# A change to a kernel

A Trainium2 kernel in Tile. Each change is traced through the code before it is run; then its result is given, and at the end why.

## The inputs

From the reference program:

~~~python
D_MODEL = 1024
BATCH = 1
SEQ = 1024
DEPTH = 2
DEC_BATCH = 1
DEC_SEQ = 64
PAST_LEN = 2048
CHUNK = 64
N_A = DEPTH // 2
N_B = DEPTH - N_A
EPS = 1e-6
D_INNER = 2 * D_MODEL
SSM_HEAD_DIM = 64
SSM_HEADS = D_INNER // SSM_HEAD_DIM
SSM_GROUPS = 4
HEADS_PER_GROUP = SSM_HEADS // SSM_GROUPS
SSM_STATE = 128
CONV_W = 4
CONV_DIM = D_INNER + 2 * SSM_GROUPS * SSM_STATE
IN_PROJ = D_INNER + CONV_DIM + SSM_HEADS
ATT_HEAD_DIM = 64
ATT_HEADS = D_MODEL // ATT_HEAD_DIM
ATT_DIM = ATT_HEADS * ATT_HEAD_DIM
BAND_CHUNKS = 8
BAND_PAST = BAND_CHUNKS * CHUNK
REL_CLIP = 256
FFN_HIDDEN = ((8 * D_MODEL + 3 * 256 - 1) // (3 * 256)) * 256
kernel_name = 'hybrid_ssd_chunkband_stream_step'
_drawn_inputs = setup_inputs
def setup_inputs(seed: int = 0) -> dict:
    key = jax.random.key(seed)
    ks = jax.random.split(key, 24)
    f32 = jnp.float32
    def nrm(k, shape, scale):
        return scale * jax.random.normal(k, shape, f32)
    cache_rows = min(BAND_PAST, PAST_LEN)
    dt0 = jnp.exp(jax.random.uniform(ks[10], (N_A, SSM_HEADS), f32, math.log(1e-3), math.log(1e-1)))
    dt_bias = dt0 + jnp.log(-jnp.expm1(-dt0))
    A_log = jnp.log(jax.random.uniform(ks[11], (N_A, SSM_HEADS), f32, 1.0, 16.0))
    return {
        'x_prompt': nrm(ks[0], (BATCH, SEQ, D_MODEL), 1.0),
        'x_sample': nrm(ks[1], (DEC_BATCH, DEC_SEQ, D_MODEL), 1.0),
        'state_ssm': nrm(ks[2], (N_A, DEC_BATCH, SSM_HEADS, SSM_HEAD_DIM, SSM_STATE), 0.5),
        'state_conv': nrm(ks[3], (N_A, DEC_BATCH, CONV_W - 1, CONV_DIM), 1.0),
        'cache_k': nrm(ks[4], (DEC_BATCH, cache_rows, ATT_HEADS, ATT_HEAD_DIM), 1.0),
        'cache_v': nrm(ks[5], (DEC_BATCH, cache_rows, ATT_HEADS, ATT_HEAD_DIM), 1.0),
        'norm_w': 1.0 + nrm(ks[6], (DEPTH, 4, D_MODEL), 0.05),
        'ssm_w_in': nrm(ks[7], (N_A, D_MODEL, IN_PROJ), D_MODEL ** -0.5),
        'ssm_conv_w': nrm(ks[8], (N_A, CONV_W, CONV_DIM), CONV_W ** -0.5),
        'ssm_conv_b': nrm(ks[9], (N_A, CONV_DIM), 0.02),
        'ssm_dt_bias': dt_bias,
        'ssm_A_log': A_log,
        'ssm_D': 1.0 + nrm(ks[12], (N_A, SSM_HEADS), 0.1),
        'ssm_norm_w': 1.0 + nrm(ks[13], (N_A, D_INNER), 0.05),
        'ssm_w_out': nrm(ks[14], (N_A, D_INNER, D_MODEL), D_INNER ** -0.5),
        'kv_norm_w': 1.0 + nrm(ks[15], (D_MODEL,), 0.05),
        'w_kv': nrm(ks[16], (D_MODEL, 2 * ATT_DIM), D_MODEL ** -0.5),
        'attn_w_q': nrm(ks[17], (N_B, D_MODEL, ATT_DIM), D_MODEL ** -0.5),
        'attn_rel_bias': nrm(ks[18], (N_B, ATT_HEADS, 2 * REL_CLIP + 1), 0.3),
        'attn_w_o': nrm(ks[19], (N_B, ATT_DIM, D_MODEL), ATT_DIM ** -0.5),
        'ffn_w_in': nrm(ks[20], (DEPTH, D_MODEL, 2 * FFN_HIDDEN), D_MODEL ** -0.5),
        'ffn_w_out': nrm(ks[21], (DEPTH, FFN_HIDDEN, D_MODEL), FFN_HIDDEN ** -0.5),
    }
def setup_inputs(seed=0):
    import zlib
    import numpy as np
    out = dict(_drawn_inputs(seed))
    spreads = {}
    factors = {}
    for name, (base, spread) in spreads.items():
        noise = np.random.default_rng([zlib.crc32(name.encode()), seed]).standard_normal(out[name].shape)
        drawn = base * np.exp(spread * noise) if base else spread * noise
        out[name] = __import__('jax').numpy.asarray(drawn.astype(out[name].dtype))
    for name, factor in factors.items():
        out[name] = (out[name] * factor).astype(out[name].dtype)
    return out
~~~

## The kernel

This version passes the check below. Parts that the changes do not touch are left out, as marked.

~~~python
from contextlib import ExitStack
import concourse.bass as bass
import concourse.tile as tile
from concourse import mybir
from concourse.masks import make_identity
from concourse._compat import with_exitstack
F32 = mybir.dt.float32
F32R = mybir.dt.float32r
I32 = mybir.dt.int32
AF = mybir.ActivationFunctionType
ALU = mybir.AluOpType
PSUM = bass.MemoryType.PSUM
DRAM = bass.MemoryType.DRAM
P = 128
D = 1024
KD = D // P
TP = 1024
TS = 64
T = TP + TS
# ... lines 20 to 23 left out
NCH = 9
CHL = [128] * 8 + [64]
HEADS = 32
# ... lines 27 to 37 left out
SSD_GAP, SSD_D = 4.4, 6.5
# ... lines 39 to 48 left out
KBUF = 5
# ... lines 50 to 53 left out
BIG, TOP = 1e30, 3e38
# ... lines 55 to 70 left out
class Stream:
# ... lines 72 to 74 left out
    def spawn(self, gen, delay=0.0):
        self.tasks.append([self.t + delay, None, gen])
# ... lines 77 to 107 left out
    def __init__(self, pool, tag, bufs, shape, dtype=F32):
        self.pool, self.tag, self.bufs, self.shape, self.dtype = pool, tag, bufs, shape, dtype
# ... lines 110 to 168 left out
class Weights:
# ... lines 170 to 212 left out
    def pair(self, it):
        r0, r1 = it["raw"]
        b11, b21, b12, b22 = r0[:, :512], r0[:, 512:], r1[:, :512], r1[:, 512:]
        if "T" not in it:
            if not self.tt.free(2):
                return False
            ta, tb = it["T"] = self.tt.get(), self.tt.get()
            g = self.nc.gpsimd.tensor_tensor
            g(ta[:, 512:], b22, b12, op=ALU.subtract)
            g(tb[:, :512], b12, b11, op=ALU.subtract)
            return True
        ta, tb = it["T"]
# ... lines 225 to 234 left out
        if "sums" not in it:
            v = self.nc.vector.tensor_tensor
            with self.tc.high_priority(self.pri):
                v(ta[:, :512], ta[:, 512:], b11, op=ALU.add)
                v(tb[:, 512:], b21, ta[:, :512], op=ALU.subtract)
# ... lines 240 to 253 left out
    def part(self, it, key, ring, v, eng=None):
# ... lines 255 to 259 left out
        if it.get("acc"):
            with self.tc.high_priority(self.pri):
                self.nc.scalar.copy(h, v)
                self.nc.scalar.activation(lo, h, AF.Copy, scale=-1.0)
# ... lines 264 to 266 left out
        with self.tc.high_priority(self.pri):
            self.nc.scalar.copy(h, v)
            (eng or self.eng or self.nc.vector).tensor_tensor(lo, v, h, op=ALU.subtract)
        it[key] = h, lo
    def scaled(self, it, r):
        self.used.append(self.hl)
        t = self.hl.get()
        for k in range(KD):
            sl, c = slice(k * P, (k + 1) * P), it["kscale"][:, k:k + 1]
            self.nc.scalar.activation(t[:, 0, sl], r[:, sl], AF.Copy, scale=c)
        for k in range(KD):
            sl, c = slice(k * P, (k + 1) * P), it["kscale"][:, k:k + 1]
            self.nc.vector.scalar_tensor_tensor(t[:, 1, sl], r[:, sl], c, t[:, 0, sl], op0=ALU.mult, op1=ALU.subtract)
# ... lines 280 to 297 left out
):
    nc = tc.nc
    V, A, G, PE = nc.vector, nc.scalar, nc.gpsimd, nc.tensor
    ctx.enter_context(tc.manual_schedule(engines={mybir.EngineType.PE}))
    st = Stream()
    def pool(es, name, bufs=1, **kw):
        return es.enter_context(tc.tile_pool(reuse_waits="tile", name=name, bufs=bufs, **kw))
    cp = pool(ctx, "cp")
    dr = ctx.enter_context(tc.tile_pool(name="dr", bufs=1, space=DRAM))
# ... lines 307 to 309 left out
    pmm = pool(ctx, "pmm", 2, space=PSUM)
    pax = pool(ctx, "pax", 2, space=PSUM)
    ident = cp.tile([P, P], F32, name="ident")
    make_identity(nc, ident)
    ones = cp.tile([P, P], F32, name="ones")
    G.memset(ones, 1.0)
    pcs = cp.tile([P, NPC], F32, name="pcs")
    A.activation(ones[:, 0:1], ones[:, 0:1], AF.Square)
    idle = pax.tile([P, 512], F32, tag="ax", name="idle")
    for _ in range(17):
        PE.matmul(idle[:, :P], ones, ones, start=True, stop=True)
    rst = cp.tile([P, NCH, NG], F32, name="rst")
    x1d = dr.tile([P, KD, T], F32, name="x1d")
# ... lines 323 to 328 stand in the diff
    yTv = yT_o.rearrange("(t p) n -> p t n", p=P)
    R = Ring(rp, "r", NR, [P, 1152])
    RX = Ring(None, "rx", 0, [P, 1024])
    W = Weights(
        nc, Ring(wp, "raw", RAWB, [P, 1024]), Ring(wp, "hl", HLB, [P, 2, 1024], F32R),
        Ring(None, "half", 0, [P, 2, 512], F32R), Ring(None, "tt", 0, [P, 1024]),
    )
# ... lines 336 to 350 left out
    def passes(ps, w, rhs, ks, n, parts=2, first=True, last=True):
# ... lines 352 to 354 left out
        for i, (kw, k) in enumerate(ks):
            h_, l_ = h[:, kw * P:(kw + 1) * P], v[:, kw * P:(kw + 1) * P]
            xh, xl = rhs(k)
            PE.matmul(ps[:, :n], h_, xh, start=(first and i == 0), stop=False)
            PE.matmul(ps[:, :n], h_, xl, start=False, stop=False)
            PE.matmul(ps[:, :n], l_, xh, start=False, stop=(last and i == nk - 1))
# ... lines 361 to 363 left out
    def unit(w, u, n, evac, parts=2, pl=None):
        ps_ = mm("mm") if pl is None else pl.tile([P, 512], F32, tag="mm", name="mmx")
# ... lines 366 to 368 left out
    def ssum_start(n):
        t = nsb.tile([P, 384], F32, tag="ssum", bufs=3, name="ssum")
        if n % P:
            G.memset(t[:, n:], 0.0)
        return t
    def add_sq(ssum, src, n, first, eng=None):
        if first:
            A.activation(ssum[:, :n], src, AF.Square)
        else:
            q = nsb.tile([P, 384], F32, tag="sq", bufs=2, name="sq")
            A.activation(q[:, :n], src, AF.Square)
            (eng or G).tensor_tensor(ssum[:, :n], ssum[:, :n], q[:, :n], op=ALU.add)
    def rstd(ssum, inv, r, nb, more=None):
        sp = ax("nst")
        if more is None:
            for i in range(nb):
                PE.transpose(sp[:, i * P:(i + 1) * P], ssum[:, i * P:(i + 1) * P], ident)
        else:
            for j, t in enumerate((ssum, more)):
                for i in range(nb):
                    c = 4 * j + i
                    PE.matmul(sp[:, c:c + 1], t[:, i * P:(i + 1) * P], ones[:, 0:1], start=True, stop=True)
# ... lines 391 to 407 left out
    def bcast(r, a, n, rb=None):
        bp = ax("nbp")
        for i in range((a + n + P - 1) // P):
            PE.transpose(bp[:, i * P:(i + 1) * P], r[:, i:i + 1].to_broadcast([P, P]), ident)
        if rb is None:
            rb = nsb.tile([P, 384], F32, tag="rb", bufs=1, name="rb")
        A.activation(rb[:, :n], bp[:, a:a + n], AF.Copy, scale=RL)
# ... lines 415 to 423 left out
    def apply_split(src, rb, wcol, n, dh, dl, eng=0):
        f = nsb.tile([P, 384], F32, tag="sq", bufs=2, name="uf")
        if eng:
            G.tensor_tensor(f[:, :n], src, rb, op=ALU.mult)
            A.activation(dh, f[:, :n], AF.Copy, scale=wcol)
            V.scalar_tensor_tensor(dl, f[:, :n], wcol, dh, op0=ALU.mult, op1=ALU.subtract)
        else:
            V.scalar_tensor_tensor(f[:, :n], src, wcol, rb, op0=ALU.mult, op1=ALU.mult)
            A.copy(dh, f[:, :n])
            V.tensor_tensor(dl, f[:, :n], dh, op=ALU.subtract)
# ... lines 434 to 442 left out
    for g in range(NG):
        if g:
            order.append((("B", g), ("C", g)))
# ... lines 446 to 453 left out
    for grp in order:
        W.plan(*[dict(src=[w_in[{"B": 32, "C": 36, "x": 16, "z": 0}[kd_] + i]]) for kd_, i in grp])
# ... lines 456 to 462 left out
    def build_y():
        for q, half in ((0, 0), (1, 0), (0, 1), (1, 1), (2, 0), (3, 0), (2, 1), (3, 1)):
# ... lines 465 to 467 left out
            for kh in range(2):
# ... lines 469 to 473 left out
                with tc.high_priority(BYP[q]):
                    for k in range(4):
# ... lines 476 to 478 left out
                        A.copy(h[:, k, :], t_)
                        V.tensor_tensor(l_[:, k, :], t_, h[:, k, :], op=ALU.subtract)
# ... lines 481 to 483 left out
    def project(qs, uq, y, src, after=None, early=None, pl=None):
        ss = {}
        for mg in MGS:
            ws = early if early and mg is MGS[0] else [W.get() for _ in mg]
            for q in qs:
                n = QS[q][1]
                st.wait_for(lambda: q in uq)
                for m, w_ in zip(mg, ws):
                    ym = y[q][m // 4][:, m % 4, :]
                    def ev(ps):
                        with tc.high_priority(HIP):
                            if src is None:
                                A.copy(ym, ps[:, :n])
                            else:
                                V.tensor_tensor(ym, src[q][m // 4][:, m % 4, :], ps[:, :n], op=ALU.add)
                    if not (ws is early and q == qs[0]):
                        unit(w_, uq[q], n, ev, pl=pl)
# ... lines 501 to 504 left out
                    if q == qs[-1]:
                        W.put()
                if mg is MGS[-1]:
                    R.put(4)
                    if src is not None and src is not y:
                        R.put(2)
# ... lines 511 to 541 stand in the diff
        def fl(t):
# ... lines 543 to 549 stand in the diff
        dtw = [sb2.tile([P, 4, 64], F32R, tag="Bn", bufs=4, name="dtw") for _ in range(2)]
        def table_task():
            ps = ax("dtn")
            for c in range(NCH):
                PE.matmul(ps[:, c * 32:(c + 1) * 32], dtT[c // 3][:64, (c % 3) * P:(c % 3 + 1) * P], stk, start=True, stop=True)
            with tc.high_priority(HIP):
                tt_ = [sb2.tile([P, 3, P], F32, tag=tg, bufs=2, name="tt") for tg in ("xe", "xe")]
                t0, t1 = (fl(t_)[:, :HW].rearrange("p (a b) -> p a b", b=HEADS) for t_ in tt_)
                t3 = dec
                V.tensor_tensor(t0, ps[:, :HW].rearrange("p (a b) -> p a b", b=HEADS), hb(pbs[:, 0:32]), op=ALU.add)
                V.scalar_tensor_tensor(fl(t1), fl(t0), -1.0, fl(t0), op0=ALU.mult, op1=ALU.min)
                A.activation(fl(t1), fl(t1), AF.Exp)
                V.tensor_scalar(fl(t3), fl(t1), LP[-1], None, op0=ALU.mult)
                for c_ in LP[-2::-1]:
# ... lines 564 to 589 stand in the diff
        rbs = [sb1.tile([P, 384], F32, name=f"rb{s}") for s in range(NSL)]
        def scaled(dst, ps, s, a, n):
            V.tensor_tensor(dst, ps[:, a:a + n], rbs[s][:, a:a + n], op=ALU.mult)
        def dt_unit(us, n, pl, tg):
            ps = pl.tile([P, 512], F32, tag=tg, name="dtp")
            for k in range(KD):
                PE.matmul(ps[:64, :n], dtw[k // 4][:, k % 4, :], us[k][0], start=(k == 0), stop=False)
                PE.matmul(ps[:64, :n], dtw[k // 4][:, k % 4, :], us[k][1], start=False, stop=(k == KD - 1))
            st.run(2.6)
            return ps
        class Conv:
            def __init__(self, ct, tag, bufs):
                self.ct, self.tag, self.bufs, self.dst, self.prev = ct, tag, bufs, {}, None
            def __call__(self, s, ps_):
                ct = self.ct
                dst = self.dst[s] = sb2.tile([P, 384], F32, tag=self.tag, bufs=self.bufs, name=self.tag)
                raw = sb2.tile([P, 390], F32, tag="craw", bufs=4, name="craw")
                if s == 0:
                    G.memset(raw[:, 0:3], 0.0)
                else:
                    G.tensor_copy(raw[:, 0:3], self.prev[:, 0:3])
                if s < 2:
                    w_ = 384
                    scaled(raw[:, 3:387], ps_, s, 0, 384)
                    self.prev = sb2.tile([P, 4], F32, tag="halo", bufs=6, name="halo")
                    G.tensor_copy(self.prev[:, 0:3], raw[:, 384:387])
                else:
                    w_ = 323
                    G.tensor_copy(raw[:, 259:262], scs[:, ct, :])
                    scaled(raw[:, 3:259], ps_, s, 0, 256)
                    scaled(raw[:, 262:326], ps_, s, 256, 64)
                    G.tensor_copy(cst[:, ct, 0:3], raw[:, 256:259])
                    G.tensor_copy(cst[:, ct, 3:6], raw[:, 323:326])
                cw = C_CW + ct * 4
                A.activation(dst[:, :w_], raw[:, 0:w_], AF.Identity, bias=col(C_CB + ct), scale=col(cw))
# ... lines 625 to 630 left out
                else:
                    A.activation(dst[:, 0:256], dst[:, :256], AF.Silu)
                    A.activation(dst[:, 256:320], dst[:, 259:323], AF.Silu)
                    G.memset(dst[:, 320:384], 0.0)
        grp_t = {}
        pair_t = {}
        def group_task(g, s):
            g_, s_ = divmod(3 * g + s - 4, 3)
            yield 0, 0, lambda: 3 * g + s < 4 or so["C"] > 3 * (4 * g_ + 3) + s_
            BT, CT = (c_.dst[s] for c_ in grp_t[g])
            n = SL[s][1]
            Bn = sb2.tile([P, 3, P], F32, tag="Bn", bufs=4, name="Bn")
            CB = sb2.tile([P, 384], F32, tag="CB", bufs=4, name="CB")
            bc_t[g, s] = Bn, CB
            ps = ax("bnp")
            for i in range(3):
                PE.transpose(ps[:, i * P:(i + 1) * P], BT[:, i * P:(i + 1) * P], ident)
            V.tensor_copy(Bn, ps[:, :3 * P].rearrange("p (a b) -> p a b", b=P))
# ... lines 649 to 657 stand in the diff
        cb_done = []
        hst = {}
        so = dict(A=0, B=0, C=0, D=0, tA=0, tC=0)
        ssgs = {}
        def ssd_task(j, s):
            g, jj = divmod(j, 4)
            xsT = pair_t[j].dst[s]
# ... lines 665 to 671 stand in the diff
                nc.sync.dma_start(h0, h0T[:, j * P:(j + 1) * P])
            pt = ax("xtp")
            for i in range(3):
                PE.transpose(pt[:, i * P:(i + 1) * P], xsT[:, i * P:(i + 1) * P], ident)
            xd = sb2.tile([P, 3, P], F32, tag="xd", name="xd")
            xe = sb2.tile([P, 3, P], F32, tag="xe", name="xe")
            def hd(ap):
                return ap.rearrange("p a (h d) -> p a h d", d=64)
            def tb(t_):
# ... lines 681 to 707 stand in the diff
            hs = []
            for i in range(3):
                c = 3 * s + i
                if c == 8:
                    hst[j] = h0
                h = hst.get(j)
                hs.append(h)
                hn = sb2.tile([P, P], F32, tag="h", bufs=6, name="hn")
                if c == 0:
                    V.tensor_copy(hn, sp[:, :P])
                else:
                    for e in range(2):
                        V.scalar_tensor_tensor(
                            hn[:, 64 * e:64 * e + 64], h[:, 64 * e:64 * e + 64],
                            cd[:, c, 2 * j + e:2 * j + e + 1], sp[:, i * P + 64 * e:i * P + 64 * e + 64],
# ... lines 723 to 727 left out
                if c == 8:
                    nc.sync.dma_start(hs_o[:, j * P:(j + 1) * P], hn)
            so["B"] = q + 1
            yield 0.8, 3.5, lambda: so["C"] == q and so["D"] >= q - 5 and st.t >= so["tC"]
            yp = pyy.tile([P, 512], F32, tag="yy", name="yp")
            for i in range(3):
                L = CHL[3 * s + i]
# ... lines 735 to 741 stand in the diff
                c = 3 * s + i
                L = CHL[c]
                if c > 0:
                    PE.matmul(yo[:, i * P:i * P + L], hs[i], CT[:, i * P:i * P + L], start=True, stop=True)
            y = sb2.tile([P, 384], F32, tag="y", bufs=6, name="y")
            V.scalar_tensor_tensor(y[:, :n], xsT[:, :n], col(C_D + j), yp[:, :n], op0=ALU.mult, op1=ALU.add)
            q0 = P if s == 0 else 0
            V.tensor_tensor(ea[:, q0:n], yo[:, q0:n], ea[:, q0:n], op=ALU.mult)
            G.tensor_tensor(y[:, q0:n], y[:, q0:n], ea[:, q0:n], op=ALU.add)
            so["C"] = q + 1
            so["tC"] = st.t + SSD_GAP
            yield 1.5, 0, lambda: (j, s) in zst and so["D"] == q
            so["D"] = q + 1
            end = V if j == XT - 1 else G
            end.tensor_tensor(y[:, :n], y[:, :n], zst[j, s][:, :n], op=ALU.mult)
            nc.sync.dma_start(yd_[:, j, o:o + n], y[:, :n])
            if jj == 0 and s == 0:
                ssgs[g] = sb2.tile([P, NCH * P], F32, tag="ssg", bufs=1, name="ssg")
                G.memset(ssgs[g][:, T:], 0.0)
# ... lines 761 to 773 left out
        def evac_of(kind, i):
            if kind == "z":
                def f(s, p_):
                    n = SL[s][1]
                    zst[i, s] = sb2.tile([P, 384], F32, tag="zs", bufs=3, name="zs")
                    scaled(zst[i, s][:, :n], p_, s, 0, n)
                    A.activation(zst[i, s][:, :n], zst[i, s][:, :n], AF.Silu)
                    if i == 15:
                        drop_u(s)
                        if s == 0:
                            st.spawn(build_y())
                return f
            if kind == "x":
                cvx = pair_t[i] = Conv(i, "xsT", 5)
                def f(s, p_):
                    cvx(s, p_)
                    st.spawn(ssd_task(i, s), SSD_D)
                return f
            if kind == "B":
                grp_t[i] = Conv(16 + i, "BT", 2), Conv(20 + i, "CT", 5)
                return grp_t[i][0]
            cvc = grp_t[i][1]
            def f(s, p_):
                cvc(s, p_)
                st.spawn(group_task(i, s), SSD_D)
            return f
# ... lines 800 to 806 stand in the diff
                nc.sync.dma_start(pcs, pc)
                for m in range(0, KD, 3):
                    w_ = min(3, KD - m)
                    x0 = R.get()[:, :w_ * n].rearrange("p (k n) -> p k n", k=w_)
                    for a_, b_ in ((0, 1), (1, w_)):
                        nc.sync.dma_start(x0[:, a_:b_, :], xTv[:, m + a_:m + b_, o:o + n])
                        if m == 0 and a_ == 0:
                            W.load()
                    xs += [x0[:, k, :] for k in range(w_)]
                xss.append(xs)
# ... lines 817 to 823 stand in the diff
                xs.append(xt)
                nc.sync.dma_start(xt, xTv[:, m, o:o + n])
            xss.append(xs)
            if s == 1:
                dtr = sb2.tile([P, 384], F32, tag="Bn", bufs=4, name="dtr")
                dtr3 = dtr[:, :256].rearrange("p (k m) -> p k m", m=32)
                nc.sync.dma_start(dtr3, w_dt.rearrange("p (k m) -> p k m", m=32))
        def raw_u(s):
            u_slice(s)
            with tc.high_priority(RWP[s]):
                for m, (uh, ul) in enumerate(u[s]):
                    A.activation(uh, xss[s][m], AF.Copy, scale=col(nwc(0, 0) + m))
                    V.scalar_tensor_tensor(ul, xss[s][m], col(nwc(0, 0) + m), uh, op0=ALU.mult, op1=ALU.subtract)
# ... lines 837 to 846 left out
        for s in range(NSL):
            raw_u(s)
            st.spawn(start_norm(s, ST_W[s]))
            st.pump()
            if s == 0:
                for i, d_ in enumerate(dtw):
                    A.copy(d_[:, :, 0:32], dtr3[:, 4 * i:4 * i + 4, :])
                    V.tensor_tensor(d_[:, :, 32:64], dtr3[:, 4 * i:4 * i + 4, :], d_[:, :, 0:32], op=ALU.subtract)
                A.activation(negA, pbs[:, 32:64], AF.Exp)
        first = [("B", 0), ("C", 0), ("x", 0)]
# ... lines 857 to 860 left out
            st.wait_for(lambda: s in done)
            ps = pend[s].pop(0)
            V.tensor_tensor(dtT[s][:64, :SL[s][1]], ps[:64, :SL[s][1]], rbs[s][:64, :SL[s][1]], op=ALU.mult)
        def finish(s):
            if s < 1:
                scale_dt(s)
            for e, ps in zip(ev, pend.pop(s)):
# ... lines 868 to 874 stand in the diff
                if s == 2:
                    pend[2] = [dps]
                    scale_dt(1)
                    scale_dt(2)
                    st.spawn(table_task(), TB_W)
            box = []
            for i in range(3):
                ps = mm("mm") if i else pl.tile([P, 512], F32, tag=tg, name="mmp")
# ... lines 883 to 891 left out
            if not s:
                dps = dt_unit(us, n, pl, tg)
            pend[s] = [dps] * (s < 2) + box
        finish(2)
        for grp in order:
# ... lines 897 to 904 left out
            for i, s in seq:
                kd_, jj_ = grp[i]
                q = 3 * jj_ + s
                if kd_ == "x":
                    st.wait_for(lambda: so["C"] > q - 5)
                elif kd_ == "z":
                    st.wait_for(lambda: so["D"] > q - 3)
                elif kd_ == "C" and q >= 5:
                    g_, s_ = divmod(q - 5, 3)
                    st.wait_for(lambda: so["C"] > 3 * (4 * g_ + 3) + s_)
# ... lines 915 to 923 left out
        st.wait_for(lambda: so["D"] == 3 * XT and len(rst_done) == NG * NSL)
# ... lines 925 to 929 left out
    def op_build(ops, done, when=lambda: True):
        n, qa, qb = ops.n, 2 * ops.b, 2 * ops.b + 1
        rings = (RX, R) if ops.b == 0 else (R,)
        L, rg = {}, {}
# ... lines 934 to 936 left out
        for nm_, kh, q in (("a11", 0, qa), ("a21", 0, qb), ("a22", 1, qb), ("a12", 1, qa)):
            L[nm_], rg[nm_] = ops.y[q][kh], ops.yring
        if ops.b:
            L["s1"], rg["s1"] = L["a21"], rg["a21"]
        def total(nm_, x_, y_, op, eng):
            yield 0, 0, R.free if nm_ == "s3" else some
            t, rg[nm_] = take(R) if nm_ == "s3" else take(*rings)
            L[nm_] = v4(t, n)
            with tc.high_priority(OPP[ops.layer][ops.b]):
                eng.tensor_tensor(L[nm_], L[x_], L[y_], op=op)
            yield 0, OS[ops.b]
        def split(nm_, keep=False):
# ... lines 949 to 955 left out
            with tc.high_priority(OPP[ops.layer][ops.b]):
                A.copy(h, L[nm_])
                V.tensor_tensor(l_, L[nm_], h, op=ALU.subtract)
# ... lines 959 to 966 left out
        sums = (
            ("s3", "a11", "a21", ALU.subtract, V), ("s2", "a22", "s3", ALU.subtract, V),
            ("s1", "a21", "a22", ALU.add, V), ("s4", "a12", "s2", ALU.subtract, V),
        )
        if ops.b:
            for x in sums:
                if x[0] not in L:
                    yield from total(*x)
                else:
                    with tc.high_priority(OPP[ops.layer][ops.b]):
                        x[4].tensor_tensor(L[x[0]], L[x[1]], L[x[2]], op=x[3])
# ... lines 978 to 1034 left out
    def plain_pairs(ts, ops, hd, px, tmp):
        n = ops.n
        ws = [(W.get(), W.get()) for t_ in ts]
        for q in range(2):
            st.wait_for(lambda: all(a_ in ops.plain for a_ in (f"a{q + 1}1", f"a{q + 1}2")))
            uq = ops.plain[f"a{q + 1}1"] + ops.plain[f"a{q + 1}2"]
            for t_, w2 in zip(ts, ws):
# ... lines 1042 to 1049 left out
                for w, e in zip(w2, (gate, mult)):
                    unit(w, uq, n, e, pl=px)
                    if q:
                        W.put()
    def run_pair(t_, pr, bs, ends, ops, hd, px, tmp, apart=False):
        tb = {b: {} for b in bs}
        for (p_, key, c0, i), b in [(x, b) for b in bs for x in PRODS] if apart else [(x, b) for x in PRODS for b in bs]:
# ... lines 1057 to 1063 left out
            for k in range(4):
                wh, wl = h[:, c0 + k * P:c0 + (k + 1) * P], v[:, c0 + k * P:c0 + (k + 1) * P]
                PE.matmul(ps, wh, ah[:, k, :], start=(k == 0), stop=False)
                PE.matmul(ps, wh, al[:, k, :], start=False, stop=False)
                PE.matmul(ps, wl, ah[:, k, :], start=False, stop=(k == 3))
# ... lines 1069 to 1074 left out
            with tc.high_priority(HIP):
                if p_ == P1:
                    x["p1"] = t_new("p1")
                    A.copy(x["p1"], ps)
                elif p_ == P6:
                    x["u2"] = t_new("u2")
                    V.tensor_tensor(x["u2"], ps, x["p1"], op=ALU.add)
                elif p_ == P2:
                    V.tensor_tensor(x["p1"], ps, x["p1"], op=ALU.add)
                    A.activation(x["p1"], x["p1"], AF.Silu)
                elif p_ == P7:
                    x["u3"] = t_new("u3")
                    V.tensor_tensor(x["u3"], ps, x["u2"], op=ALU.add)
                elif p_ == P5:
# ... lines 1089 to 1091 left out
                elif p_ == P4:
                    V.tensor_tensor(x["u3"], ps, x["u3"], op=ALU.add)
                    A.activation(x["u3"], x["u3"], AF.Silu)
                    G.tensor_tensor(x["u3"], x["u3"], x["c22"], op=ALU.mult)
                    nc.sync.dma_start(hd[:, t_, BO[b] + n:BO[b] + 2 * n], x["u3"])
                else:
                    V.tensor_tensor(x["u2"], ps, x["u2"], op=ALU.add)
                    G.tensor_tensor(x["c22"], x["p1"], x["u2"], op=ALU.mult)
# ... lines 1100 to 1104 left out
    def back(layer, start, cpost, xsrc, xmid, cpre, cpost2, xout, rb_out, done2):
        hd = hd_[layer]
        dn, ops, phase, hid = [], [Ops(0, layer), Ops(1, layer)], [0], [{}, {}, {}]
        with ExitStack() as es:
            px = pool(es, f"px{layer}", 4, space=PSUM)
            RX.pool, RX.bufs = pool(es, f"rx{layer}"), NRX
            sgp = pool(es, f"sg{layer}")
            stage[0] = lambda: sgp.tile([P, 384], F32, tag="sg", bufs=SGB, name="sg")
            def loader():
                for s, (o, n) in enumerate(SL):
                    yield 0, 0, lambda: phase[0] > (s > 0)
                    cells = Cells(n, *(((RX, 99), (R, 8)), ((R, 9), (RX, 99)), ((RX, 99), (R, 3)))[s])
                    for k in range(FT):
# ... lines 1118 to 1121 left out
                        with tc.high_priority(LDP):
                            nc.sync.dma_start(t_, hd[:, k, o:o + n])
                            A.copy(h_, t_)
                            V.tensor_tensor(l_, t_, h_, op=ALU.subtract)
# ... lines 1126 to 1134 left out
            def end(s, y, ss, more=None):
# ... lines 1136 to 1143 left out
                if more is not None:
                    xps = {}
                    def hold(ms):
                        for m in ms:
                            xps[m] = mm("xp") if m > 3 else px.tile([P, 512], F32, tag="mm", name="xp")
                            PE.matmul(xps[m][:, :n], ident, xs[m][0], start=True, stop=False)
# ... lines 1150 to 1154 left out
                    for m in range(KD):
                        ym = y[:, m, :n]
                        V.scalar_tensor_tensor(ym, ym, col(cpost2 + m), out[0], op0=ALU.mult, op1=ALU.mult)
                        if m in xps:
                            PE.matmul(xps[m][:, :n], ident, ym, start=False, stop=True)
                            A.copy(ym, xps[m][:, :n])
# ... lines 1161 to 1184 left out
                for m in range(KD):
                    uh, ul = u[s][m]
                    with tc.high_priority(ENP[s]):
                        A.copy(uh, y[:, m, :n])
                        V.tensor_tensor(ul, y[:, m, :n], uh, op=ALU.subtract)
# ... lines 1190 to 1201 left out
            with ExitStack() as e2:
# ... lines 1203 to 1207 left out
                start(ops, px, lambda q, y, ss: st.spawn(chain(layer, q, y, ss, cpost, xsrc, xmid, cpre, dn)), dn)
                for ts in PGS:
                    if ts == PGS[1]:
                        W.hx.bufs = 0
                    elif ts == PGS[-1]:
# ... lines 1213 to 1221 left out
                for t_, bs, ends in [(t_, (0, 1), (0,) if t_ == FT - 1 else ()) for t_ in range(NB0, FT)] + [(t_, (1,), (1,) if t_ == NB0 - 1 else ()) for t_ in range(NB0)]:
                    run_pair(t_, W.get(), bs, ends, ops, hd, px, tmp, t_ == NB0)
                    W.pri = 0
                    if t_ == FT - 1:
                        phase[0] = 1
                        W.lent.cap = 2
                        st.spawn(loader())
# ... lines 1229 to 1233 left out
            for s, (o, n) in enumerate(SL):
# ... lines 1235 to 1237 left out
                for m in range(KD):
# ... lines 1239 to 1241 left out
                    for k0, nk in KCH:
                        w = W.get()
                        h, v = w["w"]
                        for k in range(k0, k0 + nk):
# ... lines 1246 to 1249 left out
                            PE.matmul(ps[:, :n], wh, xh, start=(k == 0), stop=False)
                            PE.matmul(ps[:, :n], wh, xl, start=False, stop=False)
                            PE.matmul(ps[:, :n], wl, xh, start=False, stop=(k == FT - 1))
# ... lines 1253 to 1261 left out
                    else:
                        with tc.high_priority(HIP):
                            A.copy(y[:, m, :n], ps[:, :n])
                        add_sq(ss, y[:, m, :n], n, m == 0)
                    if m == 3 and s == NSL - 1 and rb_out is None:
                        st.spawn(end_load(s))
                    st.pump()
                st.spawn(end(s, y, ss, more))
# ... lines 1270 to 1274 left out
    def start_ssd(ops, px, after, dn):
# ... lines 1276 to 1278 left out
        project((0, 1), uy[1], ops[0].y, ya, lambda q, ss: after(q, ops[0].y[q], ss), pl=px)
        st.spawn(op_build(ops[0], dn, lambda: 3 in uy[1]))
# ... lines 1281 to 1283 left out
        project((2, 3), uy[0], ops[1].y, None, pl=px)
        project((2, 3), uy[1], ops[1].y, ops[1].y, lambda q, ss: after(q, ops[1].y[q], ss), pl=px)
        st.spawn(op_build(ops[1], dn))
# ... lines 1287 to 1291 left out
    NEG = -BIG
    H2 = slice(0, 64), slice(64, 128)
# ... lines 1294 to 1304 left out
    with ExitStack() as es:
        psS = es.enter_context(tc.tile_pool(reuse_waits="tile", name="psS", bufs=2, space=PSUM))
        sb2 = es.enter_context(tc.tile_pool(reuse_waits="tile", name="sba2", bufs=2))
# ... lines 1308 to 1312 left out
        def load_side(j):
            d = kqv[j]
            Cv = late["sb1"].tile([P, 4, P], F32, tag="Cv", name="Cv")
            nc.sync.dma_start(Cv, cv.rearrange("(c p) d -> p c d", p=P)[:, :, j * P:(j + 1) * P])
            Ck = []
            for e in range(2):
                cr = late["sb3"].tile([P, WIN], F32, tag="sc", bufs=4, name="cr")[:, :PAST]
                nc.sync.dma_start(cr[H2[e], :], ckT[j * P + 64 * e:j * P + 64 * e + 64, :])
                ch_ = late["sb1"].tile([P, PAST], F32R, tag=f"Ck{e}", name=f"Ck{e}")
                A.copy(ch_[H2[e], :], cr[H2[e], :])
                V.tensor_tensor(ch_[H2[1 - e], :], cr[H2[e], :], ch_[H2[e], :], op=ALU.subtract)
                Ck.append(ch_)
            d.update(Cv=Cv, Ck=Ck)
        def side_task(j):
            yield 0, 0, lambda: cur["C"] >= 9 * j
            load_side(j)
        def load_bias(j):
            bias = []
            for e in range(2):
                bt = late["sb3"].tile([P, WIN], F32, tag="bias", bufs=3, name="bias")
                nc.sync.dma_start(bt, bass.AP(rbrow.tensor, (2 * j + e) * 768, [[1, P], [1, WIN]]))
                G.memset(bt[0:64, 0:64], NEG)
                G.memset(bt[64:128, 576:640], NEG)
                bias.append(bt)
            kqv[j]["bias"] = bias
        def k_tiles():
            return [sb2.tile([P, 384], F32R, tag=f"K{e}", bufs=KBUF, name=f"K{e}") for e in range(2)]
        def evk(j):
            d = kqv[j]
            def f(s, p_):
                n = SL[s][1]
                st.wait_for(lambda: ("rb", s) in done)
                kf = sb2.tile([P, 384], F32, tag="kqv", bufs=2, name="kf")
# ... lines 1346 to 1348 left out
                for e in range(2):
                    A.copy(Kd[e][H2[e], :n], kf[H2[e], :n])
                    V.tensor_tensor(Kd[e][H2[1 - e], :n], kf[H2[e], :n], Kd[e][H2[e], :n], op=ALU.subtract)
# ... lines 1352 to 1374 left out
        def v_task(j, s, vt):
            Vn = kqv[j]["V"][s] = sb2.tile([P, 3, P], F32, tag="Vn", bufs=KBUF, name="Vn")
            pt = ax("vtp")
            for i in range(3):
                L = CHL[3 * s + i]
# ... lines 1380 to 1399 left out
        def att_task(j, b):
# ... lines 1401 to 1406 left out
            L = CHL[b]
# ... lines 1408 to 1419 left out
            parts, bank, fill = [], 0, 0
            for kd_, ko, fw in pcs_:
                if fill + fw > 512:
                    bank, fill = bank + 1, 0
# ... lines 1424 to 1428 left out
            for e in range(2):
# ... lines 1430 to 1441 left out
                with tc.high_priority(ATP):
                    for pi, (f0, f1) in enumerate([(0, split)] + ([(split, w_)] if split < w_ else [])):
                        V.tensor_tensor_reduce(
                            out=sc[:L, f0:f1], in0=sp[:L, pi, :f1 - f0], in1=brev[:, f0:f1],
                            scale=-1.0, scalar=low, op0=ALU.add, op1=ALU.min, accum_out=mx[:L, pi:pi + 1],
# ... lines 1447 to 1482 left out
        def values(blocks):
            cost = 0
            while blocks:
                j, s, i, L, nkt, w_, k0, PTs = blocks.pop(0)
# ... lines 1487 to 1505 left out
                    ot = late["sb1"].tile([P, 384], F32, tag=f"o7{s}" if j == 7 and s < 2 else "ot", name="ot")
# ... lines 1507 to 1559 left out
        for nm_, bf in (("sb1", 1), ("sb3", 3)):
            late[nm_] = es.enter_context(tc.tile_pool(reuse_waits="tile", name="sba" + nm_, bufs=bf))
# ... lines 1562 to 1572 left out
        for ps, e in zip(kv2, (evk, evv)):
# ... lines 1574 to 1604 left out
        st.wait_for(lambda: cur["C"] == 8 * NCH and 1 in uo)
# ... lines 1606 to 1696 left out
~~~

## The check

Each version is built for the chip and then run in the instruction-level simulator with its race detector on. The run must end, and the outputs must be finite and agree with the reference within bounds. A version can fail by a data race, a semaphore race, a deadlock, NaN or inf, wrong values, a read of memory that it has not written, or a refusal by the build. The simulator fills memory that was never written with NaN and refuses most reads of bytes that still belong to an earlier tile. Tile gives a tile its slot at its first write; tiles of one tag take their slots in the order in which the code first writes them, while other ready work may be reordered; a deadlock over slots is found when the kernel is built.

## Change 1, to the kernel above

~~~diff
--- before.py
+++ after.py
@@ -323,6 +323,7 @@
     x2d = dr.tile([P, KD, T], F32, name="x2d")
     x3d = dr.tile([P, KD, T], F32, name="x3d")
     yd_ = dr.tile([P, XT, T], F32, name="yscr")
+    ac_ = dr.tile([HEADS, T], F32, name="ascr")
     od_ = dr.tile([P, KD, T], F32, name="oscr")
     hd_ = [dr.tile([P, FT, T], F32, name=f"hscr{i}") for i in range(2)]
     xTv = xT.rearrange("(t p) n -> p t n", p=P)
@@ -511,31 +512,20 @@
                     if after:
                         after(q, ss[q])
     with ExitStack() as es:
-        pbc = es.enter_context(tc.tile_pool(reuse_waits="tile", name="pbc", bufs=2, space=PSUM))
-        pyy = es.enter_context(tc.tile_pool(reuse_waits="tile", name="pyy", bufs=2, space=PSUM))
+        pyy = es.enter_context(tc.tile_pool(reuse_waits="tile", name="pyy", bufs=4, space=PSUM))
         sb1 = es.enter_context(tc.tile_pool(reuse_waits="tile", name="sb1", bufs=1))
         sb2 = es.enter_context(tc.tile_pool(reuse_waits="tile", name="sb2", bufs=2))
         U = sb1.tile([P, P], F32, name="U")
         G.memset(U, 1.0)
         G.affine_select(U, U, pattern=[[1, P]], compare_op=ALU.is_ge, fill=0.0, base=0, channel_multiplier=-1)
-        mask = sb1.tile([P, P], F32, name="mask")
-        G.memset(mask, BIG)
-        G.affine_select(mask, mask, pattern=[[1, P]], compare_op=ALU.is_ge, fill=-BIG, base=0, channel_multiplier=-1)
         stk = sb1.tile([64, 32], F32, name="stk")
         V.tensor_tensor(stk, ident[0:64, 0:32], ident[0:64, 32:64], op=ALU.add)
-        sel = sb1.tile([P, 32], F32R, name="sel")
-        zero = sb1.tile([P, 1], F32, name="zero")
-        G.memset(zero, 0.0)
-        V.tensor_copy(sel[64:128, :], zero[64:128, :].to_broadcast([64, 32]))
-        V.tensor_copy(sel[0:64, :], stk)
         pbs = sb1.tile([P, 64], F32, name="pbs")
         nc.gpsimd.dma_start(pbs, pb)
         scs = sb1.tile([P, 24, 3], F32, name="scs")
         nc.gpsimd.dma_start(scs, sconv)
         cst = sb1.tile([P, 24, 6], F32, name="cst")
         negA = sb1.tile([P, 32], F32, name="negA")
-        acr = sb1.tile([P, T], F32R, name="acr")
-        A.copy(acr[64:128, :], zero[64:128, :].to_broadcast([64, T]))
         HW = NCH * HEADS
         def tab(name, pool=sb1):
             return pool.tile([P, NCH, HEADS], F32, name=name, bufs=1)
@@ -543,7 +533,7 @@
             return t.rearrange("p a b -> p (a b)")
         def hb(ap):
             return ap.unsqueeze(1).to_broadcast([P, NCH, HEADS])
-        dt, acs, dec, cd = tab("dt"), tab("acs"), tab("dec"), tab("cd")
+        dt, nac, dec, cd = tab("dt"), tab("nac"), tab("dec"), tab("cd")
         tabs = []
         dtT = [sb2.tile([P, 384], F32, tag="zs", bufs=3, name="dtT") for _ in SL]
         G.memset(dtT[2][:64, 320:], 0.0)
@@ -564,26 +554,27 @@
                     V.scalar_tensor_tensor(fl(t3), fl(t3), c_, fl(t1), op0=ALU.add, op1=ALU.mult)
                 V.scalar_tensor_tensor(fl(dt), fl(t0), 0.0, fl(t3), op0=ALU.max, op1=ALU.add)
                 V.memset(dt[64:128, 8, :], 0.0)
-                V.scalar_tensor_tensor(t0, dt, -1.0, hb(negA), op0=ALU.mult, op1=ALU.mult)
+                V.tensor_tensor(t0, dt, hb(negA), op=ALU.mult)
             yield 1.0, TB_V
             pa = ax("acsp")
             PE.matmul(pa[:, :HW], U, fl(t0), start=True, stop=True)
             with tc.high_priority(HIP):
-                V.tensor_copy(fl(acs), pa[:, :HW])
+                V.tensor_copy(fl(nac), pa[:, :HW])
             yield 0.5, 1.0
             pl_ = ax("lastp")
             PE.matmul(pl_[:, :HW], ones, fl(t0), start=True, stop=True)
             with tc.high_priority(HIP):
                 for s, (o, n) in enumerate(SL):
-                    ps = (pyy, pyy, pbc)[s].tile([P, 512], F32, tag=("yy", "yy", "bc")[s], name="acT")
+                    ps = pyy.tile([P, 512], F32, tag="yy", name="acT")
                     for i in range(3):
                         c = 3 * s + i
                         L = CHL[c]
-                        PE.transpose(ps[:32, i * P:i * P + L], acs[:L, c, :], ident[:L, :L])
-                    A.copy(acr[0:32, o:o + n], ps[:32, :n])
-                    V.tensor_tensor(acr[32:64, o:o + n], ps[:32, :n], acr[0:32, o:o + n], op=ALU.subtract)
-                V.tensor_tensor(fl(dec), pl_[:, :HW], fl(acs), op=ALU.subtract)
-                A.activation(fl(cd), pl_[:, :HW], AF.Exp)
+                        PE.transpose(ps[:32, i * P:i * P + L], nac[:L, c, :], ident[:L, :L])
+                    row = sb2.tile([P, 384], F32, tag="xd", name="row")
+                    A.copy(row[:32, :n], ps[:32, :n])
+                    nc.sync.dma_start(ac_[:, o:o + n], row[:32, :n])
+                V.tensor_tensor(fl(dec), fl(nac), pl_[:, :HW], op=ALU.subtract)
+                A.activation(fl(cd), pl_[:, :HW], AF.Exp, scale=-1.0)
                 A.activation(fl(dec), fl(dec), AF.Exp)
             yield 1.7, 2.5
             tabs.append(1)
@@ -649,9 +640,12 @@
             yield 0.33, 1.5
             ps = ax("cbp")
             for i in range(3):
-                L = CHL[3 * s + i]
-                PE.matmul(ps[:, i * P:i * P + L], BT[:, i * P:(i + 1) * P], CT[:, i * P:i * P + L], start=True, stop=True)
-            A.copy(CB[:, :n], ps[:, :n])
+                sl = slice(i * P, (i + 1) * P)
+                PE.matmul(ps[:, sl], BT[:, sl], CT[:, sl], start=True, stop=True)
+            V.tensor_tensor(
+                CB.rearrange("p (a b) -> p a b", b=P), ps[:, :384].rearrange("p (a b) -> p a b", b=P),
+                U.unsqueeze(1).to_broadcast([P, 3, P]), op=ALU.mult,
+            )
             yield 0.65, 1.0
             cb_done.append((g, s))
         bc_t = {}
@@ -665,7 +659,10 @@
             CT = grp_t[g][1].dst[s]
             o, n = SL[s]
             q = 3 * j + s
-            yield 0, 0, lambda: tabs and (g, s) in cb_done and so["A"] == q and so["C"] >= q - 1 and st.t >= so["tA"]
+            yield 0, 0, lambda: tabs and so["C"] >= q - 3
+            MT = sb2.tile([P, 2, 384], F32, tag="bp", bufs=4, name="MT")
+            nc.sync.dma_start(MT[:, :, :n], bass.AP(ac_.tensor, ac_.offset + 2 * j * T + o, [[0, P], [T, 2], [1, n]]))
+            yield 0, 0, lambda: (g, s) in cb_done and so["A"] == q and so["C"] >= q - 1 and st.t >= so["tA"]
             Bn, CB = bc_t[g, s]
             if s == 2:
                 h0 = sb2.tile([P, P], F32, tag="h0", bufs=1, name="h0")
@@ -681,27 +678,20 @@
                 return t_[:, 3 * s:3 * s + 3, 2 * j:2 * j + 2].unsqueeze(3).to_broadcast([P, 3, 2, 64])
             V.tensor_tensor(hd(xd), hd(pt[:, :384].rearrange("p (a b) -> p a b", b=P)), tb(dt), op=ALU.mult)
             G.tensor_tensor(hd(xe), hd(xd), tb(dec), op=ALU.mult)
-            MT = []
             ea = sb2.tile([P, 384], F32, tag="ea", name="ea")
             for e in range(2):
-                hh = 2 * j + e
-                bp = pbc.tile([P, 512], F32, tag="bc", name="bcp")
-                PE.matmul(bp[:, :n], sel[:, hh:hh + 1].to_broadcast([P, P]), acr[:, o:o + n], start=True, stop=True)
-                dm = sb2.tile([P, 384], F32, tag="dm", bufs=4, name="dm")
+                A.activation(ea[64 * e:64 * e + 64, :n], MT[64 * e:64 * e + 64, e, :n], AF.Exp, scale=-1.0)
+            for e in range(2):
                 for i in range(3):
                     c = 3 * s + i
-                    L = CHL[c]
-                    V.scalar_tensor_tensor(
-                        dm[:, i * P:i * P + L], bp[:, i * P:i * P + L], acs[:, c, hh:hh + 1], mask[:, :L],
-                        op0=ALU.subtract, op1=ALU.min,
-                    )
-                A.activation(ea[64 * e:64 * e + 64, :n], bp[64 * e:64 * e + 64, :n], AF.Exp)
-                A.activation(dm[:, :n], dm[:, :n], AF.Exp)
-                V.tensor_tensor(dm[:, :n], dm[:, :n], CB[:, :n], op=ALU.mult)
-                MT.append(dm)
+                    m_ = MT[:, e, i * P:i * P + CHL[c]]
+                    A.activation(m_, m_, AF.Exp, bias=nac[:, c, 2 * j + e:2 * j + e + 1], scale=-1.0)
+            V.scalar_tensor_tensor(
+                MT[:, :, :n], MT[:, :, :n], TOP, CB[:, :n].unsqueeze(1).to_broadcast([P, 2, n]), op0=ALU.min, op1=ALU.mult,
+            )
             so["A"] = q + 1
             so["tA"] = st.t + SSD_GAP
-            yield 0.7, 4.5, lambda: so["B"] == q
+            yield 0.35, 4.5, lambda: so["B"] == q
             sp = ax("sp")
             for i in range(3):
                 PE.matmul(sp[:, i * P:(i + 1) * P], Bn[:, i, :], xe[:, i, :], start=True, stop=True)
@@ -735,7 +725,7 @@
                 for e in range(2):
                     PE.matmul(
                         yp[64 * e:64 * e + 64, i * P:i * P + L], xd[:, i, 64 * e:64 * e + 64],
-                        MT[e][:, i * P:i * P + L], start=True, stop=True,
+                        MT[:, e, i * P:i * P + L], start=True, stop=True,
                     )
             yo = pyy.tile([P, 512], F32, tag="yy", name="yo")
             for i in range(3):
@@ -800,7 +790,7 @@
         stage[0] = lambda: sb2.tile([P, 390], F32, tag="craw", bufs=4, name="yt")
         xss, done = [], []
         ssg0 = sb2.tile([P, NCH * P], F32, tag="ssg", bufs=1, name="x0")
-        tags = [[], [("dm", 4)] * 4 + [("y", 6)] * 3 + [("ea", 2)], [("ea", 2)] + [("CT", 5)] * 2 + [("xd", 2)] * 2]
+        tags = [[], [("bp", 4)] * 4 + [("y", 6)] * 3 + [("ea", 2)], [("ea", 2)] + [("CT", 5)] * 2 + [("xd", 2)] * 2]
         for s, (o, n) in enumerate(SL):
             xs = []
             if s == 0:
@@ -817,7 +807,11 @@
                 W.advance()
                 continue
             for m in range(KD):
-                if m < len(tags[s]):
+                if s == 1 and m < 4:
+                    if m % 2 == 0:
+                        x2 = sb2.tile([P, 2, 384], F32, tag="bp", bufs=4, name="x0")
+                    xt = x2[:, m % 2, :n]
+                elif m < len(tags[s]):
                     xt = sb2.tile([P, 384], F32, tag=tags[s][m][0], bufs=tags[s][m][1], name="x0")[:, :n]
                 else:
                     xt = ssg0[:, (m - 5) * 384:(m - 5) * 384 + n]
@@ -868,7 +862,7 @@
                 e(s, ps)
         for s in range(NSL):
             us, n = u[s], SL[s][1]
-            pl, tg = (pyy, "yy") if s == 1 else (pbc, "bc")
+            pl, tg = pyy, "yy"
             if s:
                 dps = dt_unit(us, n, pl, tg)
                 st.pump()
~~~

### Trace

1. Hunks in order.
   - New DRAM tile `ac_` [32, 1088].
   - Pool `pbc` (2 banks) goes and `pyy` grows from 2 to 4. `mask`, `sel`, `zero` and `acr` go. `acs` becomes `nac`.
   - Table task: sign flipped; the transposed tables go through `row` (tag "xd") to `ac_`; `dec` and `cd` are rewritten.
   - Group task: `CB` is masked by `U`.
   - `ssd_task`: a new gate, then `MT` [P, 2, 384] (tag "bp", 4 slots) filled by a broadcasting DMA from `ac_`; Exp in place; clamp and multiply.
   - `yp` reads `MT[:, e, ...]`.
   - Slice 1 of the input uses "bp" tiles in halves. In the head, `pl` is `pyy`/"yy" for every slice.

2. PSUM space. `pmm` 2 + `pax` 2 + `pyy` 4 = 8 banks, where 2 + 2 + 2 + 2 stood before. This closes.

3. SBUF space. Per partition, "bp" adds 4 × 3072 − 4 × 1536 = 6144 bytes. `acr` frees 4352, `mask` 512, `sel` 128 and `zero` a padded slot of a few tens. The net growth is about 1.1 KiB. The other sizes are left out, so the total cannot be formed; a small risk remains.

4. Signs. `negA` = exp(A_log) is positive, so `t0 = dt * negA` is positive and `nac` is the positive running sum, that is, minus the old `acs`.
   - `dec`: `nac − pl_` = last − acs in old terms, then Exp: the same.
   - `cd`: Exp with `scale=-1.0` of the positive total: the same.
   - `ea`: Exp(−row) = exp(acs[l]): the same.
   - `MT`: Exp(−nac[l] + nac[s]) = exp(acs[l] − acs[s]): the same.
   - In chunk 8, `V.memset(dt[64:128, 8, :], 0.0)` keeps the bias column finite on all 128 partitions.

   This closes.

5. Mask. Does it keep the right half? `U` keeps 1 where `[[1, P]]` with multiplier −1 gives f − p ≥ 0, so l ≥ s. `CB` has s on partitions (BT stationary) and l on the free axis (CT moving), so masking `CB` is equivalent. The product now runs over 128 columns even for chunk 8. Columns 320 to 383 of BT and CT in slice 2 are set by `G.memset(dst[:, 320:384], 0.0)`, so no unwritten bytes are read. `V.tensor_tensor` has one PSUM input, as the PSUM page of the Trainium skill allows.

6. Overflow. Where l < s the exponent is positive and no longer cut off before Exp. With dt near 0.1 to 0.2 and A near 16, 127 steps reach 200 or more, above the fp32 limit of about 88.7. So Exp can give +inf in `MT`. Does inf times 0 become NaN? `V.scalar_tensor_tensor(MT, MT, TOP, CB, op0=ALU.min, op1=ALU.mult)` first takes min(inf, 3e38) = 3e38, then 3e38 × 0 = 0. For l ≥ s the exponent is at most about 0, so the clamp does nothing there. No NaN forms. The inf itself stays in `MT` between the ACT write and the Vector write, and nothing else reads it: `ea` is computed before the in-place Exp. A check that refuses any inf on the way would object; none is shown to work per instruction, so this stays a possible failure.

7. DRAM round trip. Writer: `nc.sync.dma_start(ac_[:, o:o + n], row[:32, :n])` for s = 0, 1, 2, covering [0, 384), [384, 768), [768, 1088). For s = 2 the transposes fill 128 + 128 + 64 = 320 columns, equal to n. Reader: offset `2*j*T + o`, pattern `[[0, P], [T, 2], [1, n]]`: rows 2j and 2j+1, columns o to o+n. Last trip j = 15, s = 2: row 31 ends at 31·1088 + 1088 = 34816 = 32·1088, inside. The repeated partition step is in the source only, which the DMA page of the Trainium skill permits.
   Is the read ordered after the write? That page says one queue does not order two DMAs, so a completion wait is needed. The read is emitted only once `tabs` is set, after the writes are emitted. The hand-built AP names `ac_.tensor`, the same tensor as the writes, so Tile's access history has the RAW pair and can emit the wait. The danger would be a tracker that does not see a raw AP; nothing printed shows that.

8. Slots of "bp". Gate: `so["C"] >= q - 3`. For q = 0 to 3 it holds at once, filling four slots (once `tabs`). For q = 4, C ≥ 1 means task 0 has emitted its `yp` matmuls, the last readers of MT 0. For q = 47, C ≥ 44 likewise. At any time only tasks C to C+3 hold MT: four, whatever the polling order. Earlier, slice 1 takes two "bp" tiles (m = 0 and 2), and m = 1 and 3 use the second half. Their readers in `raw_u(1)` are emitted well before `tabs`. The remaining entries `tags[1][4..7]` keep their indices. No cycle.

9. Slots of "xd". Three `row` tiles use two slots; the third waits for the first row's store, which depends on nothing later. The slice 2 inputs that used "xd" end with `raw_u(2)` and the first step of `start_norm(2)`. An ssd task's `xd` follows `tabs`. This closes.

10. Slots of "yy" in the head. Per slice one `dtp` and one `mmp`: six tiles, then three `acT`. Were the slots to go in rotation, `acT` 0, 1 and 2 would follow `dps` 1, `mmp` 1 and `dps` 2, the same predecessors as in the split pools. `scale_dt(1)` and `scale_dt(2)` are emitted before `table_task` is spawned. `mmp` 1 is evacuated by a `finish` whose call is left out, but the dependence is the one that existed before. In the steady state `yp` and `yo` have four slots instead of two. No new wait cycle.

11. In-place order. The `ea` reads, the Exp writes and the Vector update all touch `MT` through tracked tile APs. The head-e half of `ea` reads partitions 64e on, plane e, matching `yp[64 * e:64 * e + 64]`. The matmul operands `xd` and `MT` are both F32. Exp writes cover chunk lengths 128, 128, 64 in slice 2, equal to n = 320, so the multiply and matmul read only written bytes.

12. Removed names. `pbc`, `acs`, `acr`, `sel`, `zero` and `mask` appear in no other printed line.

13. Weighing. The riskiest access is the hand-built read of `ac_`; it is emitted behind `tabs` and names the same tensor, which points to an ordered pair. Next comes the inf before the clamp, closed by `op0=ALU.min` with `TOP`. Then the growth of about 1 KiB. No certain fault was found, so a pass is forecast.

Verdict before the run: it passes the check (chance of passing: 76 in 100).

### Result

The version produced NaN or inf.

~~~text
NonfiniteError: dt.float32@MT_991_set:[[768, 128], [1, 128]]_acted has 715 nonfinite elements, 4.364013671875%
~~~

## Trying a fix

Step 6 names it. `MT_991` with `[[768, 128], [1, 128]]` is one chunk of an `MT` plane after Exp; 715 of 16384 elements are the 4.364%. The `TOP` clamp comes too late: `m_` needs `nac` as its floor before Exp, after `ea` has read.

~~~diff
--- before.py
+++ after.py
@@ -686,4 +686,5 @@
                     c = 3 * s + i
                     m_ = MT[:, e, i * P:i * P + CHL[c]]
+                    V.tensor_scalar(m_, m_, nac[:, c, 2 * j + e:2 * j + e + 1], None, op0=ALU.max)
                     A.activation(m_, m_, AF.Exp, bias=nac[:, c, 2 * j + e:2 * j + e + 1], scale=-1.0)
             V.scalar_tensor_tensor(
~~~

With `m_` at least the bias, the exponent is at most 0 and Exp at most 1. For l >= s the positive running sum already meets the floor, so kept values stay; the others meet the zeros of `U` in `CB`. `ea` reads `MT` first. No tile or byte is added, only six Vector instructions per task. A value or ordering fault hidden behind the first stop remains the main risk. Chance of passing: 87 in 100.

The patched version passed the check.

The run confirms that the floor on `m_` removes the inf and that no other fault lay behind it here; the patched version was not run on a chip. The patch cures the fault by bounding the exponent. It gives up part of the change: six Vector instructions per task return before the Exp writes, and the `TOP` minimum has nothing left to cut. Subtracting `nac` and flooring at 0 before Exp would be another form.

## Why change 1 failed

The rule that decides the case is that an activation's own output must be finite. It comes from the message, which names the output of one Exp write, so a clamp in the next instruction is not seen in time. Before the change, `op0=ALU.subtract, op1=ALU.min` against `mask` put −BIG on every entry with l < s before Exp ran.

On a chip (not run) the code's arithmetic turns inf into 3e38 and then 3e38 × 0 = 0 before any matmul reads it, so only the checker objects.

The trace in hindsight. Step 6 went wrong. It derived the inf correctly and showed that no NaN follows, but left it as "a possible failure", on the ground that "none is shown to work per instruction". The check lists "NaN or inf" as a failure of its own, apart from the demand that the outputs be finite, and does not limit it to outputs.

The removed `mask` lines showed the protection, and the change moved the bound behind Exp. Step 13 then repeated the error with "closed by `op0=ALU.min` with `TOP`" and called no fault certain, although step 6's own numbers put the exponent well past 88.7 for heads with both large A and large dt.

The worry about the raw access pattern on `ac_` was no fault here: the patched version keeps that read unchanged and passes. The other counts, 8 PSUM banks and about 1.1 KiB of growth, recount correctly.

To carry over. When a change moves a causal mask from before an Exp to after it, bound the exponent of the masked entries with real numbers. Under a check that refuses inf on the way, a clamp in the next instruction comes too late, even when it makes the final value right.
